# A change to a kernel

A Trainium2 kernel in raw Bass. Each change is traced through the code before it is run; then its result is given, and at the end why.

## The inputs

From the reference program:

~~~python
D_MODEL = 1024
BATCH = 1
SEQ = 1024
DEPTH = 1
CTX_LEN = 256
GRID_W = 64
MIX_WIDTH = D_MODEL
POOL_WIDTH = MIX_WIDTH // 2
POOL_GROUPS = 4
POOL_GROUP_W = POOL_WIDTH // POOL_GROUPS
POOL_WINDOWS = (2, 4, 8, 16)
GLA_WIDTH = MIX_WIDTH - POOL_WIDTH
GLA_HEADS = 4
GLA_DV = GLA_WIDTH // GLA_HEADS
GLA_DK = GLA_DV // 2
GLA_QK = GLA_HEADS * GLA_DK
GATE_RANK = 16
GATE_NORM = 16.0
CHUNK = 32
N_EXPERTS = 16
N_GROUPS = 4
EXPERTS_PER_GROUP = N_EXPERTS // N_GROUPS
TOP_K = 2
D_EXPERT = D_MODEL // 2
MOE_BLOCK = 128
N_MOD = 6
EPS = 1e-6
IN_SPLITS = (POOL_WIDTH, POOL_WIDTH + GLA_QK, POOL_WIDTH + 2 * GLA_QK,
             POOL_WIDTH + 2 * GLA_QK + GLA_WIDTH, POOL_WIDTH + 2 * GLA_QK + 2 * GLA_WIDTH)
IN_WIDTH = IN_SPLITS[-1] + 2 * GATE_RANK
kernel_name = "hybrid_pool_gla_moe_prefix_dit"
_drawn_inputs = setup_inputs
def setup_inputs(seed: int = 0) -> dict:
    key = jax.random.key(seed)
    ks = jax.random.split(key, 22)
    nrm = lambda kk, shape, scale: scale * jax.random.normal(kk, shape, jnp.float32)
    return {
        "x": nrm(ks[0], (BATCH, SEQ, D_MODEL), 1.0),
        "c": nrm(ks[1], (BATCH, D_MODEL), 1.0),
        "ctx": nrm(ks[2], (BATCH, CTX_LEN, D_MODEL), 1.0),
        "c_ctx": nrm(ks[3], (D_MODEL,), 1.0),
        "w_mod": nrm(ks[4], (DEPTH, D_MODEL, N_MOD * D_MODEL), 0.5 * D_MODEL ** -0.5),
        "b_mod": nrm(ks[5], (DEPTH, N_MOD * D_MODEL), 0.02),
        "norm1": 1.0 + nrm(ks[6], (DEPTH, D_MODEL), 0.05),
        "norm2": 1.0 + nrm(ks[7], (DEPTH, D_MODEL), 0.05),
        "w_in": nrm(ks[8], (DEPTH, D_MODEL, IN_WIDTH), D_MODEL ** -0.5),
        "w_gk2": nrm(ks[9], (DEPTH, 2, GATE_RANK, GLA_QK), GATE_RANK ** -0.5),
        "b_gk": nrm(ks[10], (DEPTH, 2, GLA_QK), 0.5),
        "w_pool": nrm(ks[11], (DEPTH, POOL_GROUPS, POOL_GROUP_W, POOL_GROUP_W), POOL_GROUP_W ** -0.5),
        "pool_scale": 1.0 + nrm(ks[12], (DEPTH, POOL_WIDTH), 0.1),
        "gla_gain": 1.0 + nrm(ks[13], (DEPTH, GLA_DV), 0.05),
        "w_out": nrm(ks[14], (DEPTH, MIX_WIDTH, D_MODEL), MIX_WIDTH ** -0.5),
        "w_router": nrm(ks[15], (D_MODEL, N_EXPERTS), D_MODEL ** -0.5),
        "router_bias": nrm(ks[16], (N_EXPERTS,), 0.01),
        "w1": nrm(ks[17], (DEPTH, N_EXPERTS, D_MODEL, D_EXPERT), D_MODEL ** -0.5),
        "w3": nrm(ks[18], (DEPTH, N_EXPERTS, D_MODEL, D_EXPERT), D_MODEL ** -0.5),
        "w2": nrm(ks[19], (DEPTH, N_EXPERTS, D_EXPERT, D_MODEL), D_EXPERT ** -0.5),
        "norm_f": 1.0 + nrm(ks[20], (D_MODEL,), 0.05),
    }
def setup_inputs(seed=0):
    import zlib
    import numpy as np
    out = dict(_drawn_inputs(seed))
    spreads = {}
    factors = {'ctx': 4.025, 'c_ctx': 4.714, 'gla_gain': 3.256}
    for name, (base, spread) in spreads.items():
        noise = np.random.default_rng([zlib.crc32(name.encode()), seed]).standard_normal(out[name].shape)
        drawn = base * np.exp(spread * noise) if base else spread * noise
        out[name] = __import__('jax').numpy.asarray(drawn.astype(out[name].dtype))
    for name, factor in factors.items():
        out[name] = (out[name] * factor).astype(out[name].dtype)
    return out
~~~

## The kernel

This version passes the check below. Parts that the changes do not touch are left out, as marked.

~~~python
from contextlib import ExitStack
import numpy as np
import concourse.bass as bass
from concourse import mybir
F32 = mybir.dt.float32
I32 = mybir.dt.int32
F32R = mybir.dt.float32r
ALU = mybir.AluOpType
ACT = mybir.ActivationFunctionType
AX = mybir.AxisListType
P = 128
D = 1024
KC = D // P
NX = 8
NCT = 2
NT = NX + NCT
N_MOD = 6
EPS = 1e-6
GRID_W = 64
GRID_H = NX * P // GRID_W
WINDOWS = (2, 4, 8, 16)
NG = len(WINDOWS)
HALF = 512
# ... lines 24 to 35 left out
NE = 16
NGR = 4
MAXB = 31
NB = MAXB + 1
UNIT = KC * HALF
BIG = 1.0e30
# ... lines 42 to 49 left out
def hybrid_block(nc, x, c, ctx_in, c_ctx, w_mod, b_mod, norm1, norm2, w_in, w_gk2, b_gk, w_pool,
                 pool_scale, gla_gain, w_out, w_router, router_bias, w1, w3, w2, norm_f, inv_counts, out):
    with ExitStack() as stack:
        def sb(name, shape, dt=F32):
# ... lines 54 to 56 left out
        ARENA = 49152
# ... lines 58 to 62 left out
        O_HX = 2 * UNIT
# ... lines 64 to 70 left out
        O_L = O_T + NT * D
# ... lines 72 to 81 left out
        O_F = O_S + NX * HALF
        O_Q = O_F + 4096
        qdec = at(O_Q, "p (t d a i) -> p t d a i", NX * HALF, t=NX, d=2, a=2)
        O_K = O_Q + NX * HALF
# ... lines 86 to 88 left out
        O_G = O_V + NT * HALF
        gate = at(O_G, "p (t n) -> p t n", NX * HALF, t=NX)
        O_U = O_G + NX * HALF
# ... lines 92 to 117 left out
        x2 = at(O_L, "p (t n) -> p t n", NX * D, t=NX)
        g1b, a2b = (at(O_HX + i * D, None, D) for i in range(2))
        assert O_L == O_HX + UNIT
        s2b = at(O_F, None, D)
        hx2 = at(O_F + D, "p (s n) -> p s n", 2 * D, s=2)
        hx2T = at(O_F + 3 * D, None, D)
# ... lines 124 to 131 left out
        xTh = sb("xTh", [P, D], F32R)
        w1h = sb("w1h", [P, UNIT], F32R)
        w3l = sb("w3l", [P, UNIT], F32R)
        w1l = sb("w1l", [P, UNIT], F32R)
# ... lines 136 to 138 left out
        xTl = sb("xTl", [P, D], F32R)
# ... lines 140 to 152 left out
        ident = sb("ident", [P, P])
# ... lines 154 to 159 left out
        score = sb("score", [P, NX, NE])
        silu_c = sb("silu_c", [P, KC])
        sel = sb("sel", [P, 2])
        mod = sb("mod", [P, 2, KC, 2])
        a1 = sb("a1", [P, KC, 2])
        stat = sb("stat", [P, 4 * NT + 8])
# ... lines 166 to 177 left out
        bias_b = sb("bias_b", [P, NE])
        ps = stack.enter_context(nc.psum_tensor("ps", [P, 8, 512], F32))
        PADS = NX * P
        hx_dram = nc.dram_tensor("hx_rows", [PADS + P, D], F32).ap()
# ... lines 182 to 197 left out
        S = {n: sem(n) for n in names}
# ... lines 199 to 201 left out
        hx2_stored, stored = ([sem(f"{n}{i}") for i in range(2)] for n in ("hx2_stored", "stored"))
        w_loaded, w_high, w_split = ([sem(f"{n}_{w}") for w in ("w1", "w3", "w2")] for n in ("w_loaded", "w_high", "w_split"))
# ... lines 204 to 207 left out
        def link(eng, chain, ins):
            name, count = chain
            count[0] += 1
            ins.then_inc(S[name], 1)
            eng.wait_ge(S[name], count[0])
# ... lines 213 to 257 left out
        for m in range(2, len(parts)):
            for i in range(2):
                step = {2: part_end[0] - 1, 5: group_no[("k", 1, 0)] + i, 6: group_no[("q", 0, 1)], 7: part_end[6] - 1}.get(m)
                pieces_at.setdefault(block_end(m - 1, i) - 1 if step is None else step, []).append((m, i))
# ... lines 262 to 277 left out
            s, v = evac[group_no[g]]
            return S[s], v
        def steps():
            fwd = [NX, NX + 1] + list(range(NX))
            bwd = [NX + 1, NX] + list(range(NX - 1, -1, -1))
# ... lines 283 to 289 stand in the diff
                             nbl=[1, NE], cb=[1, NE + 8], cb2=[1, NE + 8], base=[1, NE], rank=[NX, NE],
                             s12=[2, NX], ssum=[NX, 1], wk=[2, NX], dest=[2, NX],
                             blkf=[2, NX], posf=[2, NX], prior=[NX, 2 * NGR]).items():
# ... lines 293 to 299 stand in the diff
        iota_p = sb("iota_p", [P, P])
        iota_e = sb("iota_e", [P, NE])
        tokid = sb("tokid", [P, NX])
        thresh = sb("thresh", [P, KC])
        ones = sb("ones", [P, P])
# ... lines 305 to 315 left out
        NEW = NE
        def entry(eng, b):
            word = eng.value_load(tabs[0:1, bass.ds(b, 1)], min_val=0, max_val=NE + NEW - 1)
            return word & (NE - 1), word
# ... lines 320 to 323 left out
        def _(sp):
            def load_rows(t):
                src = x[0, t * P:(t + 1) * P, :] if t < NX else ctx_in[0, (t - NX) * P:(t - NX + 1) * P, :]
                sp.dma_start(rows[t], src).then_inc(row_loaded[t], 16)
            def load_mod(j):
                sp.dma_start(early_mod[j], wmod_v[:, :, j * HALF:(j + 1) * HALF]).then_inc(mod_loaded[j], 16)
            def load_last_mod(part):
                ks = slice(4 * part, 4 * part + 4)
                sp.dma_start(early_mod[3][:, ks, :], wmod_v[:, ks, 3 * HALF:4 * HALF]).then_inc(mod_loaded[3 + part], 16)
            def load_part(m):
                if m == 2:
                    sp.wait_ge(S["mod_turned"], 1)
                    sp.wait_ge(S["ss_ready"], NT)
                elif m >= 3:
                    sp.wait_ge(S["proj_done"], part_end[m - 2])
                col = parts[m][1]
                sp.dma_start(raw_for(m).rearrange("p (k n) -> p k n", k=KC), win_v[:, :, col:col + HC]).then_inc(part_loaded[m % 2], 16)
            def load_late(q):
                if q >= 2:
                    sp.wait_ge(S["late_used"], q - 1)
                else:
                    sp.wait_ge(S["mod_turned"], 1)
                col, k = (4 + q // 4) * HALF, 2 * (q % 4)
                sp.dma_start(late_in[:, q % 2], wmod_v[:, k:k + 2, col:col + HALF]).then_inc(late_loaded[q % 2], 16)
# ... lines 348 to 356 left out
            for t in range(3, NT):
                if t >= 8:
                    sp.wait_ge(S["turned"], t - 7)
# ... lines 360 to 368 left out
            for h in range(2):
                sp.wait_ge(S["proj_done"], group_no[("g", 1, 1 + 4 * h)] + 1)
                sp.dma_start(out_w[h], wout_v[:, :, h * HALF:(h + 1) * HALF]).then_inc(out_loaded[h], 16)
            def load_expert(e, turn, first=False):
                for j, w in enumerate((w1, w3, w2)):
                    n = 3 * turn + j
                    if first and n < 2:
                        sp.wait_ge(S["y_done"], 2 * (NX - 1) + j + 1)
# ... lines 377 to 383 stand in the diff
                    if not (first and turn == 0):
                        sp.wait_ge(w_loaded[j], 16 * e)
                    k = KC if j < 2 else 4
                    sp.dma_start(raw[:, (n % PLACES) * UNIT:][:, 0:UNIT].rearrange("p (k n) -> p k n", k=k),
                                 w[0, bass.ds(e, 1)].rearrange("o (k p) n -> p (o k) n", p=P)).then_inc(w_loaded[j], 16)
            for e in range(PLACES):
                load_expert(e, e, first=True)
            with sp.Fori(1, NE // PLACES) as group:
                for turn in range(PLACES):
                    load_expert(group * PLACES + turn, turn)
            for done in w_split:
                sp.wait_ge(done, 2 * NE)
            sp.wait_ge(S["moe_done"], 1)
            for t in range(NX):
                sp.dma_start(x2[:, t, :], x_dram[t * P:(t + 1) * P, :]).then_inc(row_loaded[t], 16)
            for t in range(NX):
                sp.wait_ge(S["fout_ready"], t + 1)
                sp.dma_start(out[0, t * P:(t + 1) * P, :], x2[:, t, :]).then_inc(stored[t % 2], 16)
            for par in range(2):
                sp.wait_ge(stored[par], 16 * NX // 2)
        @block.gpsimd
        def _(pool):
            cc = ("consts", [0])
            link(pool, cc, pool.memset(ident[:, :], 0.0))
            link(pool, cc, pool.affine_select(out=ident[:, :], in_=ident[:, :], compare_op=ALU.not_equal, fill=1.0, base=0,
# ... lines 409 to 488 left out
            for par in range(2):
                pool.wait_ge(hx2_stored[par], 16 * NX // 2)
# ... lines 491 to 498 left out
            def add_rows(b, s):
# ... lines 500 to 502 left out
                pool.indirect_dma_start(out=x_dram, out_offset=bass.IndirectOffsetOnAxis(ap=block_dst[:, :], axis=0),
                                        in_=ysb[:, s, :], in_offset=None, compute_op=ALU.add).then_inc(S["y_added"], 16)
# ... lines 505 to 537 left out
        def _(act):
# ... lines 539 to 556 left out
            def mod_out(j):
                act.wait_ge(S["mod_used"], j + 1)
                act.activation(mod_rows[:, j * HALF:(j + 1) * HALF], ps[:, 4 + j, :], ACT.Copy).then_inc(S["mod_row"], 1)
# ... lines 560 to 568 left out
            def hx_high(t):
                act.wait_ge(S["hx_a"], t + 1)
                act.wait_ge(S["hx_v"], t + 1)
                act.activation(hx_h[:, t], hx_full[t], ACT.Copy).then_inc(S["hx_high"], 1)
            def part_high(m, i):
# ... lines 574 to 576 left out
                act.activation(piece(high_for(m)[:, :], m, i), piece(raw_for(m), m, i), ACT.Copy).then_inc(S["part_high"], 1)
# ... lines 578 to 588 left out
            def decay_exp(t):
                act.wait_ge(S["cum_done"], t + 1)
                for d in range(2):
# ... lines 592 to 595 left out
                    end = P - 1 if d == 0 else 0
# ... lines 597 to 646 left out
            for n in range(NT + 1):
                if n < NT:
# ... lines 649 to 651 left out
                    act.activation(ktok[:, :, :, :].rearrange("p d a n -> p (d a n)"), ps[:, 4, :], ACT.Copy).then_inc(S["kt_ready"], 1)
# ... lines 653 to 655 left out
            for t in range(NX):
                act.dma_start(x2[:, t, :], x[0, t * P:(t + 1) * P, :]).then_inc(row_loaded[t], 16)
            for first, dst in ((0, g1b), (4, a2b), (2, s2b)):
                act.dma_start(dst, m_dram[first:first + 2, :].rearrange("(o k) p -> o (k p)", o=1).partition_broadcast(P))\
                    .then_inc(S["bcast_loaded"], 16)
            act.dma_start(hx2T, norm2.partition_broadcast(P)).then_inc(S["bcast_loaded"], 16)
            def turned_out(u, h):
# ... lines 663 to 669 stand in the diff
                    act.activation(uT[:, g, h * HALF:(h + 1) * HALF], ps[:, 5 + h, :], ACT.Copy,
                                   scale=small[:, 80 + g:81 + g]).then_inc(S["mixp_ready"], 1)
            def scores_out(u):
                act.wait_ge(S["logit_done"], u + 1)
                act.activation(score[:, u, :], ps[:, 7, 0:NE], ACT.Sigmoid).then_inc(S["rl_out"], 1)
            act.preload_act_table(ACT.Sigmoid)
            for t in range(NX + 2):
                u = t - 2
                if t == 0:
# ... lines 679 to 686 stand in the diff
                        act.wait_ge(S["o_done"], t + 1)
                        act.activation(sqg[:, h, :], ps[:, 2 + h, 0:256], ACT.Square).then_inc(S["osq_ready"], 1)
                if t == 0:
                    mixed_pool(2)
                    mixed_pool(3)
                if t >= 2:
                    turned_out(u, 1)
                if t < NX:
                    act.wait_ge(S["ot_done"], t + 1)
                    act.activation(gate[:, t, :], ps[:, 4, :], ACT.Copy, scale=small[:, 84:85]).then_inc(S["mixg_ready"], 1)
                if 1 <= t <= NX:
                    w = t - 1
                    act.wait_ge(S["x2_ready"], 2 * (w + 1))
                    if w >= 2:
                        act.wait_ge(hx2_stored[w % 2], 16 * (w // 2))
                    act.activation(hx2[:, w % 2, :], x2[:, w, :], ACT.Square, accum_out=stat[:, w:w + 1]).then_inc(S["ss2_ready"], 1)
                    if w == 0:
# ... lines 704 to 714 stand in the diff
                act.activation(half_of(j, w_hi[j][:, :], k), half_of(j, raw[:, bass.ds(base, UNIT)], k), ACT.Copy).then_inc(w_high[j], 1)
            for j in range(3):
                act.wait_ge(w_loaded[j], 16)
                for k in range(2):
                    high(j, j * UNIT, k)
            act.wait_ge(S["table_ready"], 1)
            nb = act.value_load(tabs[0:1, T_NB:T_NB + 1], min_val=1, max_val=MAXB)
            def turn_out(b):
                act.wait_ge(S["x_turned"], b + 1)
                act.activation(xTh[:, :], ps[:, 0:2, :].rearrange("p h n -> p (h n)"), ACT.Copy).then_inc(S["xh_ready"], 1)
            def gate_up(b):
                act.wait_ge(S["l1a"], b + 1)
                act.activation(hsil, ps[:, 2, :], ACT.Silu).then_inc(S["silu_done"], 1)
            def hidden_high(b, k):
                act.wait_ge(S["htb" if k else "hta"], b + 1)
                act.activation(hTh[:, k * 256:(k + 1) * 256], ps[:, 5, k * 256:(k + 1) * 256], ACT.Copy)\
# ... lines 731 to 736 left out
            with act.Fori(0, NB // 2) as pair:
                i = pair * 2
                for s in range(2):
                    with act.If(i + s < nb):
                        b = i + s
                        e, word = entry(act, b)
                        with act.If(word > NE - 1):
                            place = [place_of(e, j) for j in range(3)]
                            arrived(0, e)
                            act.wait_ge(S["l1a_half"], b + 1)
# ... lines 747 to 775 left out
            for t in range(NX):
# ... lines 777 to 779 left out
                act.activation(sqf, x2[:, t, :], ACT.Square, accum_out=stat[:, t:t + 1]).then_inc(S["fss_ready"], 1)
        @block.vector
        def _(dve):
# ... lines 783 to 785 left out
            dve.wait_ge(S["consts"], 2)
            dve.tensor_reduce(sel[:, :], ident[:, :].rearrange("p (g w) -> p w g", g=4)[:, 0:2, :], AX.X, ALU.add).then_inc(S["pads_ready"], 1)
# ... lines 788 to 809 left out
            for w in range(2):
                dve.tensor_tensor(mod[:, 0:2, :, w], ps[:, 4, 0:32].rearrange("p (s k w) -> p s k w", s=2, w=2)[:, :, :, w],
                                  b_cols[:, 0:2, :], ALU.add).then_inc(S["mod_added"], 1)
            dve.wait_ge(S["mod_added"], 2)
            for w in range(2):
                dve.scalar_tensor_tensor(out=a1[:, :, w], in0=mod[:, 1, :, w], scalar=1.0, in1=small[:, 16:24],
                                         op0=ALU.add, op1=ALU.mult).then_inc(S["mod_ready"], 1)
# ... lines 817 to 827 left out
            sc = ("s_chain", [0])
# ... lines 829 to 846 left out
            def late_row(i):
# ... lines 848 to 851 left out
                dve.tensor_tensor(mrow, ps[0:1, 7, :], bmod_row, ALU.add).then_inc(S["mrow_ready"], 1)
# ... lines 853 to 862 left out
            def pool_steps():
                dve.wait_ge(S["pool_w_loaded"], 48)
                dve.wait_ge(S["proj_done"], group_no[("k", 1, 2)] + 1)
                for g, w in enumerate(WINDOWS):
# ... lines 867 to 874 left out
                    while L <= w:
                        lo, n = 8 - h, GRID_H + w - L
# ... lines 877 to 893 left out
                    while L <= w:
                        lo, n = 8 - h, GRID_W + w - L
# ... lines 896 to 962 left out
            for n, tt in enumerate(steps()):
# ... lines 964 to 971 left out
                if n >= 1:
# ... lines 973 to 975 left out
                    link(dve, sc, ins)
                dve.wait_ge(S["kv_done"], n + 1)
                for d in range(2):
                    t = tt[d]
                    for a in range(2):
                        kv = ps[:, 5, (2 * d + a) * P:(2 * d + a + 1) * P]
                        if n >= 1:
                            ins = dve.scalar_tensor_tensor(out=state[:, d, a, :], in0=kv, scalar=dec2[:, t, d, a:a + 1],
                                                           in1=state[:, d, a, :], op0=ALU.mult, op1=ALU.add)
                        else:
                            ins = dve.tensor_scalar(state[:, d, a, :], kv, dec2[:, t, d, a:a + 1], None, ALU.mult)
                ins.then_inc(S["state_step"], 1)
            def residual(u, h):
                cols = slice(h * HALF, (h + 1) * HALF)
                dve.wait_ge(S["y_done"], 2 * u + h + 1)
# ... lines 991 to 996 stand in the diff
                    dve.wait_ge(S["sc_done"], t + 1)
                    for h in range(2):
                        dve.tensor_tensor(smask[:, h].rearrange("p d (a i) -> p d a i", a=2), ps[:, h, :].rearrange("p (d a i) -> p d a i", d=2, a=2),
                                          mask[:, :, :].unsqueeze(2).broadcast_to([P, 2, 2, P]), ALU.mult).then_inc(S["sc_masked"], 1)
# ... lines 1001 to 1003 left out
                    dve.tensor_tensor(ssum, smask[:, :, 0, :], smask[:, :, 1, :], ALU.add).then_inc(S["s_summed"], 1)
                if t >= 1:
                    if u == 0:
                        dve.wait_ge(S["bcast_loaded"], 64)
                        link(dve, sc, dve.scalar_tensor_tensor(out=a2b, in0=a2b, scalar=1.0, in1=hx2T, op0=ALU.add, op1=ALU.mult))
                    dve.wait_ge(row_loaded[u], 32)
                    if u >= 2:
                        dve.wait_ge(hx2_stored[u % 2], 16 * (u // 2))
                        dve.wait_ge(S["hx2_turned"], 2 * (u - 1))
                    residual(u, 0)
                if t < NX:
                    dve.wait_ge(S["osq_ready"], 2 * t + 2)
                    dve.tensor_reduce(ost[:, 0:4], sqg.rearrange("p h (a n) -> p (h a) n", a=2), AX.X, ALU.add).then_inc(S["oss_ready"], 1)
                    dve.wait_ge(S["opow_ready"], t + 1)
                    if t >= 1:
                        dve.wait_ge(S["ot_done"], t)
                    on = onorm.rearrange("p (a h n) -> p a h n", a=2, h=2)
                    for h in range(2):
                        dve.tensor_tensor(on[:, :, h, :], ps[:, 2 + h, 0:256].rearrange("p (a n) -> p a n", a=2),
# ... lines 1023 to 1070 stand in the diff
            for k, oh in enumerate(("oh1", "oh2")):
                v(dve.tensor_tensor(R["eq"], score[:, :, :], R[oh], ALU.mult))
                v(dve.tensor_reduce(R["s12"][:, k, :], R["eq"], AX.X, ALU.add))
            v(dve.tensor_tensor(R["ssum"].rearrange("p t o -> p (t o)"), R["s12"][:, 0, :], R["s12"][:, 1, :], ALU.add))
            v(dve.reciprocal(R["ssum"], R["ssum"]))
            v(dve.tensor_tensor(R["wk"], R["s12"], R["ssum"].rearrange("p t o -> p (o t)").unsqueeze(1).broadcast_to([P, 2, NX]), ALU.mult))
            dve.wait_ge(S["rank_done"], 1)
            tot = ps[:, 7, NTE:NTE + NE]
            v(dve.tensor_tensor(cmp16[:, :, :], tot.unsqueeze(2).broadcast_to([P, NE, KC]),
                                thresh[:, :].unsqueeze(1).broadcast_to([P, NE, KC]), ALU.is_gt))
            nbl = R["nbl"].rearrange("p o e -> p (o e)")
            v(dve.tensor_reduce(nbl, cmp16[:, :, :], AX.X, ALU.add))
            cb, cb2 = (R[n].rearrange("p o e -> p (o e)") for n in ("cb", "cb2"))
            v(dve.tensor_scalar(cb[:, 8:], nbl, 1.0, None, ALU.max))
            for sh in (1, 2, 4, 8):
                v(dve.tensor_tensor(cb2[:, 8:], cb[:, 8:], cb[:, 8 - sh:8 + NE - sh], ALU.add))
                cb, cb2 = cb2, cb
            first = cb[:, 7:7 + NE].unsqueeze(1).broadcast_to([P, NX, NE])
            def tables():
                v(dve.tensor_copy(tabs[:, T_NB:T_NB + 1], cb[:, 8 + NE - 1:8 + NE]))
                v(dve.tensor_tensor(cmpb, iota_p[:, 0:NB].unsqueeze(2).broadcast_to([P, NB, NE]),
                                    cb[:, 8:].unsqueeze(1).broadcast_to([P, NB, NE]), ALU.is_ge))
                v(dve.tensor_reduce(ebf[:, :], cmpb, AX.X, ALU.add))
                v(dve.tensor_scalar(ebf[:, :], ebf[:, :], float(NE - 1), None, ALU.min))
                v(dve.tensor_scalar(new_e[:, :], ebf[:, 0:NB - 1], 1.0 - NEW, None, ALU.mult))
                v(dve.scalar_tensor_tensor(out=tabs[:, 0:NB - 1], in0=ebf[:, 1:NB], scalar=float(NEW), in1=new_e[:, :],
                                           op0=ALU.mult, op1=ALU.add))
# ... lines 1098 to 1100 left out
                v(dve.tensor_tensor(R["eq"], R["rank"], R[oh], ALU.mult))
# ... lines 1102 to 1106 left out
            for k in range(2):
                here = slice(k * NX, (k + 1) * NX)
# ... lines 1109 to 1112 left out
                dve.tensor_tensor(onehot[:, here, :], iota_p[:, :].unsqueeze(1).broadcast_to([P, NX, P]),
                                  R["posf"][:, k, :].unsqueeze(2).broadcast_to([P, NX, P]), ALU.is_equal).then_inc(S["slots_done"], 1)
# ... lines 1115 to 1120 left out
            dve.scalar_tensor_tensor(out=slot_tok[:, 0:NB], in0=ps[:, 6, 256:256 + NB], scalar=float(PADS), in1=pad_row[:, :],
                                     op0=ALU.add, op1=ALU.add).then_inc(S["tok_table"], 1)
            tables()
            dve.sem_inc(S["table_ready"], 1)
            for k in range(2):
                dve.wait_ge(w_high[0], k + 1)
                dve.tensor_tensor(half_of(0, w1l[:, :], k), half_of(0, raw[:, 0:UNIT], k), half_of(0, w1h[:, :], k).bitcast(F32), ALU.subtract)\
                    .then_inc(w_split[0], 1)
            for par in range(2):
                dve.wait_ge(hx2_stored[par], 16 * NX // 2)
            dve.wait_ge(w_high[1], 1)
            dve.tensor_tensor(half_of(1, w3l[:, :], 0), half_of(1, raw[:, UNIT:2 * UNIT], 0), half_of(1, w3h[:, :], 0).bitcast(F32), ALU.subtract)\
                .then_inc(w_split[1], 1)
# ... lines 1134 to 1136 left out
            def turn_out(b):
                dve.wait_ge(S["xh_ready"], b + 1)
                dve.tensor_tensor(xTl[:, :], ps[:, 0:2, :].rearrange("p h n -> p (h n)"), xTh[:, :].bitcast(F32), ALU.subtract)\
                    .then_inc(S["xT_ready"], 1)
            def low(j, base, e, k):
                dve.wait_ge(w_high[j], 2 * e + (k + 1))
                dve.sem_inc(S["load_seen"], 1)
                dve.tensor_tensor(half_of(j, w_lo[j][:, :], k), half_of(j, raw[:, bass.ds(base, UNIT)], k),
                                  half_of(j, w_hi[j][:, :], k).bitcast(F32), ALU.subtract).then_inc(w_split[j], 1)
# ... lines 1146 to 1151 left out
            def hidden_low(b, k):
                cols = slice(k * 256, (k + 1) * 256)
# ... lines 1154 to 1156 left out
            def weigh(b, s, pair):
                dve.wait_ge(S["l2_done"], b + 1)
                dve.wait_ge(S["y_free"], b + 1)
                for h in range(2):
                    cols = slice(h * HALF, (h + 1) * HALF)
                    dve.scalar_tensor_tensor(out=ysb[:, s, cols], in0=ps[:, 6 + h, :], scalar=slot_w[:, bass.ds(b, 1)],
                                             in1=g2b[:, cols], op0=ALU.mult, op1=ALU.mult).then_inc(S["y_ready"], 1)
# ... lines 1164 to 1201 left out
        def _(pe):
            pe.wait_ge(S["small_loaded"], 16 * 7)
            pe.wait_ge(S["consts"], 2)
            pe.transpose(ps[:, 7, 0:85], small_rows[:, :], ident[0:85, 0:85]).then_inc(S["small_turned"], 1)
# ... lines 1206 to 1285 left out
            def logits(t):
                if t == 0:
                    pe.wait_ge(S["gk_loaded"], 48)
                    pe.wait_ge(S["consts"], 25)
# ... lines 1290 to 1370 left out
            def outputs(t):
# ... lines 1372 to 1374 left out
                for a in range(2):
                    for d in range(2):
                        for h in range(2):
                            r = slice(DK * h, DK * h + DK)
# ... lines 1379 to 1385 left out
            def turn_outputs(t):
# ... lines 1387 to 1389 left out
                for h in range(HEADS):
                    ins = pe.transpose(ps[:, 4, h * P:(h + 1) * P], onorm[:, h * DV:(h + 1) * DV], ident[:, :])
                ins.then_inc(S["ot_done"], 1)
            def project_out(t, h):
# ... lines 1394 to 1398 left out
                        pe.wait_ge(S["mixp_ready"], 2 * NG)
                if t >= 1:
                    pe.wait_ge(S["gated"], 2 * (t - 1) + h + 1)
                for k in range(KC):
                    m = uT[:, k, t * P:(t + 1) * P] if k < NG else gate[:, t, (k - NG) * P:(k - NG + 1) * P]
# ... lines 1404 to 1421 stand in the diff
            for t in range(NX + 2):
                if t < NX:
                    scores(t)
                if t == 0:
                    mix_pooled(0)
# ... lines 1427 to 1444 left out
            pe.wait_ge(S["rl_out"], NX)
            pe.wait_ge(S["route_ready"], 1)
            pre = rt["pre"][:, 3:, :].rearrange("p t e -> p (t e)")
            pe.matmul(ps[:, 7, 0:NTE], strict[:, :], rt["sel"][:, 4:, :].rearrange("p t e -> p (t e)"), start=True, stop=False)
            pe.matmul(ps[:, 7, 0:NTE], ones[:, :], pre[:, 0:NTE], start=False, stop=True)
            pe.matmul(ps[:, 7, NTE:NTE + NE], ones[:, :], pre[:, NTE:NTE + NE], start=True, stop=True).then_inc(S["rank_done"], 1)
# ... lines 1451 to 1463 left out
            def turn_block(b):
                pe.wait_ge(S["gathered"], 16 * b + 16)
                for k in range(KC):
                    ins = pe.transpose(ps[:, k // 4, (k % 4) * P:(k % 4 + 1) * P], xg[:, k * P:(k + 1) * P], ident[:, :])
                ins.then_inc(S["x_turned"], 1)
            def product(out_ap, parts, lhs, w_parts, cols, start, stop):
                for n, (l, w) in enumerate(((0, 0), (0, 1), (1, 0))):
                    ins = pe.matmul(out_ap, parts[l][:, lhs], w_parts[w][:, cols], start=start and n == 0, stop=stop and n == 2)
                return ins
            turn_block(0)
            with pe.Fori(0, NB // 2) as pair:
                i = pair * 2
                for s in range(2):
                    with pe.If(i + s < nb):
# ... lines 1478 to 1492 stand in the diff
                                    pe.wait_ge(w_split[1], 2 * e + (q + 1))
                                col = k * HALF + q * 256
                                ins = product(ps[:, 3 + q, 0:256], x_parts, slice(k * P, (k + 1) * P), (w3h, w3l),
                                              slice(col, col + 256), k == 0, k == KC - 1)
                                if q == 1 and k == 3:
                                    pe.wait_ge(S["hid_a"], b + 1)
                                    for m in range(2):
                                        h_ins = pe.transpose(ps[:, 5, m * P:(m + 1) * P], hid[:, m * P:(m + 1) * P], ident[:, :])
# ... lines 1501 to 1505 left out
                        for k in range(4):
                            if k % 2 == 0:
                                pe.wait_ge(w_split[2], 2 * e + (k // 2 + 1))
                            if k == 2:
                                pe.wait_ge(S["hT_b"], b + 1)
                            for h in range(2):
                                col = k * D + h * HALF
                                ins = product(ps[:, 6 + h, :], h_parts, slice(k * P, (k + 1) * P), (w2h, w2l),
                                              slice(col, col + HALF), k == 0, k == 3)
                            if k == 1:
                                ins.then_inc(S["l2_half"], 1)
                            if k == 0:
                                pe.wait_ge(S["hid_b"], b + 1)
                                for m in range(2):
                                    h_ins = pe.transpose(ps[:, 5, (2 + m) * P:(3 + m) * P], hid[:, (2 + m) * P:(3 + m) * P], ident[:, :])
                                h_ins.then_inc(S["htb"], 1)
                        ins.then_inc(S["l2_done"], 1)
_INS = ["x", "c", "ctx", "c_ctx", "w_mod", "b_mod", "norm1", "norm2", "w_in", "w_gk2", "b_gk", "w_pool",
        "pool_scale", "gla_gain", "w_out", "w_router", "router_bias", "w1", "w3", "w2", "norm_f"]
_OUT = (1, NX * P, D)
def kernel(**inputs):
# ... lines 1527 to 1532 left out
    values = [(name, _np.ascontiguousarray(inputs[name])) for name in _INS] + [("inv_counts", box_inverse_counts())]
# ... lines 1534 to 1540 left out
~~~

## The check

Each version is built for the chip and then run in the instruction-level simulator with its race detector on. The run must end, and the outputs must be finite and agree with the reference within bounds. A version can fail by a data race, a semaphore race, a deadlock, NaN or inf, wrong values, a read of memory that it has not written, or a refusal by the build. The simulator fills memory that was never written with NaN and refuses most reads of bytes that still belong to an earlier tile. The race detector takes semaphore waits and drains, with what follows from them, as order. Queue order serves between TensorE's matmuls and transposes, except in the row-tile case below; on another engine it does not order a compute instruction's write after an earlier compute instruction's read, whatever the distance. It also counts as data races, when nothing orders them, two engines on one PSUM bank and 32-partition quadrant, reads included; two matmuls from different row tiles of one tiling mode into one bank and quadrant; and two Pool instructions in which different Q7 cores both read or both write the same 16 partitions, the cores being counted from each operand's start partition. A wait on an engine's compute instruction covers its earlier compute instructions. Most reads of SBUF or PSUM bytes last written under another tensor's name are refused, padding included.

## Change 1, to the kernel above

~~~diff
--- before.py
+++ after.py
@@ -283,7 +283,7 @@
             return list(zip(fwd, bwd))
         NTE = NX * NE
         rt = {}
-        rt_at = O_U
+        rt_at = O_Q + 4 * HALF
         for n, shape in dict(sbias=[NX, NE], hi=[32, 2], lo=[32, 2], t1=[32, 1], t2=[32, 1],
                              gm=[NX, 1], geq=[NX, NGR], goh=[NX, NGR], mb=[NX, NE], mx=[NX, 1], eq=[NX, NE],
                              oh1=[NX, NE], oh2=[NX, NE], sel=[4 + NX, NE], pre=[4 + NX, NE], pre2=[4 + NX, NE], tot=[1, NE],
@@ -293,7 +293,7 @@
             width = shape[0] * shape[1]
             rt[n] = at(rt_at, "p (a b) -> p a b", width, a=shape[0])
             rt_at += width
-        assert rt_at <= ARENA
+        assert rt_at <= O_K
         cmp16 = at(O_G + HALF, "p (e k) -> p e k", NE * KC, e=NE)
         desti = sb("desti", [P, 2, NX], I32)
         posi = sb("posi", [P, 2, NX], I32)
@@ -377,7 +377,7 @@
                     elif first and n == 2:
                         sp.wait_ge(S["pads_stored"], 16 * 2)
                         sp.wait_ge(S["x2_stored"], 16 * NX)
-                        sp.wait_ge(S["hx2_ready"], NX)
+                        sp.wait_ge(S["hx2_ready"], NX + 1)
                     elif not (first and n == 3):
                         sp.wait_ge(w_split[(j + 2) % 3], 2 * e - (2 if j == 0 else 0))
                         sp.sem_inc(S["load_seen"], 1)
@@ -663,7 +663,7 @@
                 act.wait_ge(S["hx2_turned"], 2 * u + h + 1)
                 if h == 0 and u >= 1:
                     act.wait_ge(S["logit_done"], u)
-                act.activation(hx2T[:, h * HALF:(h + 1) * HALF], ps[:, 7, :], ACT.Copy).then_inc(S["hx2T_ready"], 1)
+                act.activation(hx2T[:, h * HALF:(h + 1) * HALF], ps[:, h if u == NX - 1 else 7, :], ACT.Copy).then_inc(S["hx2T_ready"], 1)
             def mixed_pool(g):
                 for h in range(2):
                     act.wait_ge(S["mixp_done"], 2 * g + h + 1)
@@ -679,8 +679,9 @@
                     mixed_pool(0)
                     mixed_pool(1)
                 if t >= 2:
-                    act.wait_ge(S["hx2_ready"], u + 1)
-                    act.dma_start(hx_dram[u * P:(u + 1) * P, :], hx2[:, u % 2, :]).then_inc(hx2_stored[u % 2], 16)
+                    if u < NX - 1:
+                        act.wait_ge(S["hx2_ready"], u + 1)
+                        act.dma_start(hx_dram[u * P:(u + 1) * P, :], hx2[:, u % 2, :]).then_inc(hx2_stored[u % 2], 16)
                     turned_out(u, 0)
                 if t < NX:
                     for h in range(2):
@@ -704,11 +705,14 @@
                         for spare in (x_dram, hx_dram):
                             act.dma_start(spare[PADS:PADS + P, :], x2[:, w, :]).then_inc(S["pads_stored"], 16)
                     act.dma_start(x_dram[w * P:(w + 1) * P, :], x2[:, w, :]).then_inc(S["x2_stored"], 16)
+                if u == NX - 1:
+                    act.wait_ge(S["hx2_ready"], NX + 1)
+                    act.dma_start(hx_dram[u * P:(u + 1) * P, :], hx2[:, u % 2, :]).then_inc(hx2_stored[u % 2], 16)
                 if t >= 2:
                     scores_out(u)
             act.wait_ge(S["rl_out"], NX)
             act.wait_ge(S["x2_stored"], 16 * NX)
-            act.wait_ge(S["hx2_ready"], NX)
+            act.wait_ge(S["hx2_ready"], NX + 1)
             act.dma_start(g2b, m_dram[6:8, :].rearrange("(o k) p -> o (k p)", o=1).partition_broadcast(P))\
                 .then_inc(S["g2_loaded"], 16)
             def high(j, base, k):
@@ -991,6 +995,47 @@
                 dve.tensor_tensor(hx2[:, u % 2, cols], ps[:, 5 + h, :], g1b[:, cols], ALU.mult).then_inc(S["gated"], 1)
                 dve.wait_ge(S["gated"], 2 * u + h + 1)
                 dve.tensor_tensor(x2[:, u, cols], x2[:, u, cols], hx2[:, u % 2, cols], ALU.add).then_inc(S["x2_ready"], 1)
+            dve.wait_ge(S["consts"], 26)
+            rc = ("r_chain", [0])
+            v = lambda ins: link(dve, rc, ins)
+            R = rt
+            def clear_counts():
+                for n in ("sel", "pre", "pre2"):
+                    dve.memset(R[n][:, 0:4, :], 0.0)
+                dve.memset(R["cb"][:, :, 0:8], 0.0)
+                v(dve.memset(R["cb2"][:, :, 0:8], 0.0))
+            def choose(first_tile, end):
+                nt, here, quads = end - first_tile, slice(first_tile, end), slice(first_tile * NGR, end * NGR)
+                dve.wait_ge(S["rl_out"], end)
+                v(dve.tensor_tensor(R["sbias"][:, here, :], score[:, here, :], bias_b[:, :].unsqueeze(1).broadcast_to([P, nt, NE]), ALU.add))
+                G = R["sbias"][:, here, :].rearrange("p t (g j) -> p (t g) j", j=4)
+                hi, lo, t1, t2 = (R[n][:, quads, :] for n in ("hi", "lo", "t1", "t2"))
+                v(dve.tensor_tensor(hi, G[:, :, 0:2], G[:, :, 2:4], ALU.max))
+                v(dve.tensor_tensor(lo, G[:, :, 0:2], G[:, :, 2:4], ALU.min))
+                v(dve.tensor_tensor(t1, hi[:, :, 0:1], hi[:, :, 1:2], ALU.max))
+                v(dve.tensor_tensor(t2, hi[:, :, 0:1], hi[:, :, 1:2], ALU.min))
+                v(dve.tensor_tensor(hi[:, :, 0:1], lo[:, :, 0:1], lo[:, :, 1:2], ALU.max))
+                v(dve.tensor_tensor(t2, t2, hi[:, :, 0:1], ALU.max))
+                v(dve.tensor_tensor(t1, t1, t2, ALU.add))
+                gsc = t1.rearrange("p (t g) o -> p t (g o)", g=NGR)
+                def first_best(oh, values, eq, weights, shape):
+                    mx = R["mx"][:, here, :]
+                    v(dve.tensor_reduce(mx, values, AX.X, ALU.max))
+                    v(dve.tensor_tensor(eq, values, mx.broadcast_to(shape), ALU.is_equal))
+                    v(dve.tensor_tensor(eq, eq, weights.unsqueeze(1).broadcast_to(shape), ALU.mult))
+                    v(dve.tensor_reduce(mx, eq, AX.X, ALU.max))
+                    v(dve.tensor_tensor(oh, eq, mx.broadcast_to(shape), ALU.is_equal))
+                oh0, mb, eq = (R[n][:, here, :] for n in ("goh", "mb", "eq"))
+                first_best(oh0, gsc, R["geq"][:, here, :], iota_e[:, NE - NGR:NE], [P, nt, NGR])
+                mb4 = mb.rearrange("p t (g j) -> p (t g) j", j=4)
+                goh = oh0.rearrange("p t g -> p (t g)").unsqueeze(2).broadcast_to([P, nt * NGR, 4])
+                v(dve.tensor_tensor(mb4, G, goh, ALU.mult))
+                v(dve.tensor_scalar(oh0, oh0, BIG, -BIG, ALU.mult, ALU.add))
+                v(dve.tensor_tensor(mb4, mb4, goh, ALU.add))
+                first_best(R["oh1"][:, here, :], mb, eq, iota_e[:, :], [P, nt, NE])
+                v(dve.scalar_tensor_tensor(out=mb, in0=R["oh1"][:, here, :], scalar=-BIG, in1=mb, op0=ALU.mult, op1=ALU.add))
+                first_best(R["oh2"][:, here, :], mb, eq, iota_e[:, :], [P, nt, NE])
+                v(dve.tensor_tensor(R["sel"][:, 4 + first_tile:4 + end, :], R["oh1"][:, here, :], R["oh2"][:, here, :], ALU.add))
             for t in range(NX + 1):
                 u = t - 1
                 if t < NX:
@@ -1023,48 +1068,18 @@
                                           ost[:, 8 + 2 * h:10 + 2 * h].unsqueeze(2).broadcast_to([P, 2, DV]), ALU.mult).then_inc(S["on_ready"], 1)
                     dve.wait_ge(S["on_ready"], 2 * t + 2)
                     dve.tensor_tensor(onorm, onorm, gate[:, t, :], ALU.mult).then_inc(S["og_ready"], 1)
+                if u == NX - 1:
+                    clear_counts()
+                    choose(0, NX - 2)
                 if t >= 1:
                     residual(u, 1)
                     dve.wait_ge(S["pow2_ready"], u + 1)
-                    link(dve, sc, dve.scalar_tensor_tensor(out=hx2[:, u % 2, :], in0=x2[:, u, :], scalar=stat[:, 2 * NT + u:2 * NT + u + 1],
-                                                           in1=a2b, op0=ALU.mult, op1=ALU.mult))
-                    dve.tensor_tensor(hx2[:, u % 2, :], hx2[:, u % 2, :], s2b, ALU.add).then_inc(S["hx2_ready"], 1)
-            dve.wait_ge(S["consts"], 26)
-            rc = ("r_chain", [0])
-            v = lambda ins: link(dve, rc, ins)
-            R = rt
-            dve.wait_ge(S["y_done"], 2 * NX)
-            for n in ("sel", "pre", "pre2"):
-                dve.memset(R[n][:, 0:4, :], 0.0)
-            dve.memset(R["cb"][:, :, 0:8], 0.0)
-            v(dve.memset(R["cb2"][:, :, 0:8], 0.0))
-            dve.wait_ge(S["rl_out"], NX)
-            v(dve.tensor_tensor(R["sbias"], score[:, :, :], bias_b[:, :].unsqueeze(1).broadcast_to([P, NX, NE]), ALU.add))
-            G = R["sbias"].rearrange("p t (g j) -> p (t g) j", j=4)
-            v(dve.tensor_tensor(R["hi"], G[:, :, 0:2], G[:, :, 2:4], ALU.max))
-            v(dve.tensor_tensor(R["lo"], G[:, :, 0:2], G[:, :, 2:4], ALU.min))
-            v(dve.tensor_tensor(R["t1"], R["hi"][:, :, 0:1], R["hi"][:, :, 1:2], ALU.max))
-            v(dve.tensor_tensor(R["t2"], R["hi"][:, :, 0:1], R["hi"][:, :, 1:2], ALU.min))
-            v(dve.tensor_tensor(R["hi"][:, :, 0:1], R["lo"][:, :, 0:1], R["lo"][:, :, 1:2], ALU.max))
-            v(dve.tensor_tensor(R["t2"], R["t2"], R["hi"][:, :, 0:1], ALU.max))
-            v(dve.tensor_tensor(R["t1"], R["t1"], R["t2"], ALU.add))
-            gsc = R["t1"].rearrange("p (t g) o -> p t (g o)", g=NGR)
-            def first_best(oh, values, eq, weights, shape):
-                v(dve.tensor_reduce(R["mx"], values, AX.X, ALU.max))
-                v(dve.tensor_tensor(eq, values, R["mx"].broadcast_to(shape), ALU.is_equal))
-                v(dve.tensor_tensor(eq, eq, weights.unsqueeze(1).broadcast_to(shape), ALU.mult))
-                v(dve.tensor_reduce(R["mx"], eq, AX.X, ALU.max))
-                v(dve.tensor_tensor(oh, eq, R["mx"].broadcast_to(shape), ALU.is_equal))
-            first_best(R["goh"], gsc, R["geq"], iota_e[:, NE - NGR:NE], [P, NX, NGR])
-            mb4 = R["mb"].rearrange("p t (g j) -> p (t g) j", j=4)
-            goh = R["goh"].rearrange("p t g -> p (t g)").unsqueeze(2).broadcast_to([P, NX * NGR, 4])
-            v(dve.tensor_tensor(mb4, G, goh, ALU.mult))
-            v(dve.tensor_scalar(R["goh"], R["goh"], BIG, -BIG, ALU.mult, ALU.add))
-            v(dve.tensor_tensor(mb4, mb4, goh, ALU.add))
-            first_best(R["oh1"], R["mb"], R["eq"], iota_e[:, :], [P, NX, NE])
-            v(dve.scalar_tensor_tensor(out=R["mb"], in0=R["oh1"], scalar=-BIG, in1=R["mb"], op0=ALU.mult, op1=ALU.add))
-            first_best(R["oh2"], R["mb"], R["eq"], iota_e[:, :], [P, NX, NE])
-            v(dve.tensor_tensor(R["sel"][:, 4:, :], R["oh1"], R["oh2"], ALU.add))
+                    for cols in [slice(0, D)] if u < NX - 1 else [slice(0, HALF), slice(HALF, D)]:
+                        link(dve, sc, dve.scalar_tensor_tensor(out=hx2[:, u % 2, cols], in0=x2[:, u, cols],
+                                                               scalar=stat[:, 2 * NT + u:2 * NT + u + 1],
+                                                               in1=a2b[:, cols], op0=ALU.mult, op1=ALU.mult))
+                        dve.tensor_tensor(hx2[:, u % 2, cols], hx2[:, u % 2, cols], s2b[:, cols], ALU.add).then_inc(S["hx2_ready"], 1)
+            choose(NX - 2, NX)
             for src, dst, sh in (("sel", "pre", 1), ("pre", "pre2", 2), ("pre2", "pre", 4)):
                 v(dve.tensor_tensor(R[dst][:, 4:, :], R[src][:, 4:, :], R[src][:, 4 - sh:4 + NX - sh, :], ALU.add))
             dve.sem_inc(S["route_ready"], 1)
@@ -1404,18 +1419,26 @@
                     ins = pe.matmul(ps[:, 5 + h, :], m, w[:, k, :], start=(k == 0), stop=(k == KC - 1))
                 ins.then_inc(S["y_done"], 1)
             def turn_normed(u, h):
-                if h == 0:
+                bank = h if u == NX - 1 else 7
+                if u == NX - 1:
+                    pe.wait_ge(S["hx2_ready"], u + h + 1)
+                elif h == 0:
                     pe.wait_ge(S["hx2_ready"], u + 1)
                     if u >= 1:
                         pe.wait_ge(S["rl_out"], u)
                 else:
                     pe.wait_ge(S["hx2T_ready"], 2 * u + 1)
                 for k in range(4):
-                    ins = pe.transpose(ps[:, 7, k * P:(k + 1) * P], hx2[:, u % 2, (4 * h + k) * P:(4 * h + k + 1) * P], ident[:, :])
+                    ins = pe.transpose(ps[:, bank, k * P:(k + 1) * P], hx2[:, u % 2, (4 * h + k) * P:(4 * h + k + 1) * P], ident[:, :])
                 ins.then_inc(S["hx2_turned"], 1)
             def router(u):
-                pe.wait_ge(S["hx2T_ready"], 2 * u + 2)
+                if u == NX - 1:
+                    pe.wait_ge(S["rl_out"], u)
                 for k in range(KC):
+                    if k == 0:
+                        pe.wait_ge(S["hx2T_ready"], 2 * u + (1 if u == NX - 1 else 2))
+                    elif (u, k) == (NX - 1, 4):
+                        pe.wait_ge(S["hx2T_ready"], 2 * u + 2)
                     ins = pe.matmul(ps[:, 7, 0:NE], hx2T[:, k * P:(k + 1) * P], w_rt[:, k, :],
                                     start=(k == 0), stop=(k == KC - 1))
                 ins.then_inc(S["logit_done"], 1)
@@ -1478,15 +1501,19 @@
                         b = i + s
                         e, _ = entry(pe, b)
                         x_parts, h_parts = (xTh, xTl), (hTh, hTl)
-                        pe.wait_ge(S["xT_ready"], b + 1)
-                        for k in range(KC):
-                            if k % 4 == 0:
-                                pe.wait_ge(w_split[0], 2 * e + (k // 4 + 1))
-                            ins = product(ps[:, 2, :], x_parts, slice(k * P, (k + 1) * P), (w1h, w1l),
-                                          slice(k * HALF, (k + 1) * HALF), k == 0, k == KC - 1)
-                            if k == 3:
-                                ins.then_inc(S["l1a_half"], 1)
-                        ins.then_inc(S["l1a"], 1)
+                        pe.wait_ge(S["xh_ready"], b + 1)
+                        for k0 in (0, 4):
+                            pe.wait_ge(w_split[0], 2 * e + (k0 // 4 + 1))
+                            for k in range(k0, k0 + 4):
+                                for w in (w1h, w1l):
+                                    pe.matmul(ps[:, 2, :], xTh[:, k * P:(k + 1) * P], w[:, k * HALF:(k + 1) * HALF],
+                                              start=(k == 0 and w is w1h), stop=False)
+                            if k0 == 0:
+                                pe.wait_ge(S["xT_ready"], b + 1)
+                            for k in range(k0, k0 + 4):
+                                ins = pe.matmul(ps[:, 2, :], xTl[:, k * P:(k + 1) * P], w1h[:, k * HALF:(k + 1) * HALF],
+                                                start=False, stop=(k == KC - 1))
+                            ins.then_inc(S["l1a" if k0 else "l1a_half"], 1)
                         for q, done in enumerate(("l1b", "l1c")):
                             for k in range(KC):
                                 if k == 0:
~~~

### Trace

1. Inventory.
 - `rt_at` moves the routing scratch from `O_U` to `O_Q + 4 * HALF`, bounded by `O_K`.
 - SP's third load (n == 2) waits for `hx2_ready` NX + 1.
 - ACT `turned_out` reads bank h for u = 7, else bank 7.
 - ACT's tile-7 store to `hx_dram` moves after both turned copies and waits for 9. The `g2b` wait becomes 9.
 - DVE routing becomes `clear_counts` and `choose(first, end)`. It runs for tiles 0 to 5 at u = 7 and for tiles 6 and 7 after the loop. The `consts` 26 wait moves ahead of the loop, and the `y_done` 16 wait goes away.
 - DVE splits tile 7's `hx2` into halves, with two `hx2_ready` increments.
 - PE `turn_normed(7, h)` uses bank h, and `router(7)` has split waits.
 - PE's w1 product starts on `xh_ready`, runs the high-x terms first, then the low-x terms.

2. Space. The region `O_Q + 2048` to `O_Q + 4096` is 2048 words. The widths are sbias 128, hi 64, lo 64, t1 32, t2 32, gm 8, geq 32, goh 32, mb 128, mx 8, eq 128, oh1 128, oh2 128, sel 192, pre 192, pre2 192, tot 16. That makes 1504. Then nbl 16, cb 24, cb2 24, base 16, rank 128, s12 16, ssum 8, wk 16, dest 16, blkf 16, posf 16, prior 64 bring it to 1864. 1864 words are 7456 bytes of 8192, so the assert holds.

3. Who else uses those bytes? `qdec[:, 4:8]` lives there. The first write is `clear_counts()` at DVE t = 8. At t = 7 DVE ran `dve.wait_ge(S["osq_ready"], 2 * t + 2)`, which is 16. ACT raises that after `act.wait_ge(S["o_done"], t + 1)`, which is 8, so scores and outputs of all tiles are over. `hx2T` ends at `O_F + 4D = O_Q`, so it stays clear. Dropping `y_done` 16 matches leaving `uT`, which `project_out(7, 1)` still reads. Later arena names in lines 92 to 117 and 124 to 131 are not printed. `onehot` is 2048 words and would just fit in the first half of Q, but its place is unseen.

4. Can `choose(0, 6)` deadlock? It needs `rl_out` 6, from ACT `scores_out(5)` at ACT t = 7. In that iteration ACT needs `ot_done` 8 and `x2_ready` 14. DVE gave 14 in its t = 7, through `residual(6, 1)`, and `on_ready`/`og_ready` for tile 7 precede its t = 8. `logit_done` 6 needs `hx2_ready` 6 and ACT's turned copies of tile 5, all earlier. ACT's t = 8 waits for `x2_ready` 16, which follows `choose`, but `rl_out` 6 is already raised by then. PE's `project_out(7, 1)` needs `gated` 14, also given. No cycle appears in the printed lines; the order of PE's calls (1427 to 1444) is left out.

5. `dve.wait_ge(S["consts"], 26)` is now before tile 0. Could Pool's 26th link depend on the DVE tile loop? PE already waits for 25 in `logits(0)`, so 25 is early. The 26th stands in lines 409 to 488, left out. This remains a risk, not a finding.

6. `choose` by hand, first call: nt = 6, here 0:6, quads 0:24. G is [P, 24, 4], `t1` is [P, 24, 1] and `gsc` is [P, 6, 4]. `goh` broadcasts to [P, 24, 4], and `sel` gets rows 4:10. Second call: nt = 2, quads 24:32, `sel` rows 10:12. All 12 rows of `sel` are thus written, rows 0:4 by the memset. `goh` is a view of `oh0`, so after the BIG scaling it reads the new values, as before. Every step is linked, and the unlinked memsets precede one linked memset whose wait covers them. `score` is covered by `rl_out`. `mx` slices are separate. Full `oh1`, `oh2` and `sel` are complete when the later code reads them.

7. `bias_b` is now read after `rl_out` 6 rather than 8. Its load is left out; `consts` 26 still precedes the read.

8. `hx2_ready` values: tiles 0 to 6 give 1 to 7, tile 7 gives 8 and 9. PE `turn_normed(7, 0)` waits for 8 and reads columns 0:512. The concurrent DVE writes are to columns 512:1024. h = 1 waits for 9. ACT's store waits for `NX + 1`, as do SP's load over `g1b`/`a2b` and the `g2b` load. Only DVE increments, so no wait is met by a different source. Pool's 128-row requirement is unchanged: each `hx2_stored` still gets four stores.

9. Banks 0 and 1. The last users are tile 7's scores, read by DVE through `sc_masked`. `ssum` follows those masks, and DVE's `hx2_ready` 8 is later on the same engine, so PE's wait for 8 covers the reads. ACT's read of bank 0 waits for `hx2_turned` 15, of bank 1 for 16. PE may write bank 1 while ACT reads bank 0, which are different banks. Later `turn_block(0)` reuses both after PE's `rl_out` NX wait, and ACT's copies precede `scores_out(7)` on that engine.

10. Bank 7 for `router(7)`. Its former guard was in `turn_normed`; now `pe.wait_ge(S["rl_out"], u)`, 7, stands before the matmuls. ACT raises 7 after reading bank 7 for tile 6's logits and turned copies. k = 0 waits for `hx2T_ready` 15, k = 4 for 16. ACT's second copy writes only columns 512 and up. The overwrite of tile 6's `hx2T` is held by ACT's `logit_done` 7. The accumulation group is alone in its bank: start at k = 0, stop at k = 7.

11. ACT t = 9: `turned_out(7, 0)`, `turned_out(7, 1)`, store at 9, `scores_out(7)`. PE needs none of the store. Pool's gather waits for the store's completion, not its issue, so the move costs no order.

12. The w1 product. Block b: PE waits for `xh_ready` b + 1, then `w_split[0]` 2e + 1. Terms are xTh·w1h and xTh·w1l for k 0 to 3. It then waits for `xT_ready` and adds xTl·w1h for k 0 to 3. The second half waits for `w_split[0]` 2e + 2, with the same three terms. start is true once (`k == 0 and w is w1h`), stop once, at the final k = 7. That is 24 matmuls, as in `product`, only in another order in fp32. Operands are F32R on both sides.

13. Does leaving `xT_ready` expose bank 2? Its readers are ACT's Silu of block b - 1, and PE waited for `hid_a` b in that block, which is built from `hsil`. For block 0, PE's `rl_out` 8 covers ACT's squares. DVE's `onorm` read precedes its `hx2_ready` 9. Banks 0 and 1 are turned again only after `xT_ready` b + 1, waited for within the block, so DVE's subtract is finished.

14. `l1a_half` is raised by xTl·w1h at k = 3, after every read of the first halves of w1h and w1l, so ACT's overwrite stays safe. Increments per block stay at one for both `l1a_half` and `l1a`. The turn_out and low on DVE that block b's waits need do not depend on PE having passed this point in block b, so the swapped wait order makes no cycle in the printed lines.

15. Weighing. No printed line gives a fault. The riskiest new access is `clear_counts()` over `qdec`, closed by DVE's `osq_ready` 16 wait. What remains open is unseen: the 26th `consts` link, and late names over Q's upper half. The forecast is a pass; a data race or wrong values from an unseen overlay would be the next most likely result.

Verdict before the run: it passes the check (chance of passing: 77 in 100).

### Result

The version passed the check. It also gave the right result on a Trainium2 chip.

## Why change 1 passed

A near version failed with a data race:

~~~text
PsumBankConflict: PSUM bank conflict (core 0): PE WRITE(ps) and the earlier Activation READ(ps) both use PSUM bank 7, partitions 0-31, and nothing orders them: the earlier instruction is Activation instruction #284 and engine PE is only synchronized with Activation instructions through #283.
Prior Instruction I-1219 : ACT Activation wait:S[hx2_turned]>=2 out=[dt.float32@arena_set+26112:[[49152, 128], [1, 512]]] in=[dt.float32@ps_set+3584:[[4096, 128], [1, 512]], 0, 1, 0] func=ActivationFunctionType.Copy  update:S[hx2T_ready]++1
[cut]
~~~

From that version to this one:

~~~diff
--- before.py
+++ after.py
@@ -1436,6 +1436,8 @@
                     pe.wait_ge(S["rl_out"], u)
                 for k in range(KC):
-                    if k % 4 == 0:
-                        pe.wait_ge(S["hx2T_ready"], 2 * u + k // 4 + 1)
+                    if k == 0:
+                        pe.wait_ge(S["hx2T_ready"], 2 * u + (1 if u == NX - 1 else 2))
+                    elif (u, k) == (NX - 1, 4):
+                        pe.wait_ge(S["hx2T_ready"], 2 * u + 2)
                     ins = pe.matmul(ps[:, 7, 0:NE], hx2T[:, k * P:(k + 1) * P], w_rt[:, k, :],
                                     start=(k == 0), stop=(k == KC - 1))
~~~

The weakest place is `router`, which writes `ps[:, 7, 0:NE]`. For tiles 0 to 6, `turned_out(u, 1)` also reads bank 7, so the first matmul must follow both copies. `2 * u + (1 if u == NX - 1 else 2)` does that: it waits for 2u + 2, which is 2 for tile 0 and 14 for tile 6. Only tile 7 may start at 15, because its copies read banks 0 and 1. There `rl_out` 7 orders the earlier bank-7 reads, and `hx2T_ready` 16 guards the columns that k = 4 uses.

The near version had `2 * u + k // 4 + 1` for every tile. At k = 0 of tile 0 that waits for 1. The message's prior instruction, `I-1219`, waits `S[hx2_turned]>=2` and reads bank 7, which is tile 0's h = 1 copy. The PE write is not named; it is likely `router(0)` at k = 0. Its wait of 2 at k = 4 comes after the bank has been written.

The deciding rule is that two engines on one PSUM bank and quadrant need order, reads included. It comes from the check and the message. The Trainium skill's PSUM page describes the same collision as a hardware error. The near version on a chip: not run.

The trace in hindsight. The forecast was right. Step 10 came nearest: it closes tile 7 with `rl_out` 7, `hx2T_ready` 15 and 16. It does not test the 2u + 2 branch for tiles 0 to 6, where the near version broke.

Step 8 is false in "Pool's 128-row requirement": the printed Pool wait is `16 * NX // 2`, that is 64 on each of two semaphores. Its four stores each are right.

Steps 3, 4, 5 and 7 left doubts on unprinted lines: names over Q's upper half, PE's call order, the 26th `consts` link, the `bias_b` load. The simulator pass settles them for the checker. Step 13's claim about when banks 0 and 1 are turned again also rests on left-out lines.

To carry over. When a wait is split so that a matmul starts after half of its operand is copied, check the output bank as well as the operand: while the other half's copy still reads that bank, the first matmul must wait for it, in every iteration that keeps the shared bank.
